# A change to a kernel

A Trainium2 kernel in raw Bass. Each change is traced through the code before it is run; then its result is given, and at the end why.

## The inputs

From the reference program:

~~~python
D_MODEL = 1024
BATCH = 1
SEQ = 512
DEPTH = 1
CTX_LEN = 256
GRID_W = 64
EPS = 1e-6
ATT_HEADS = 8
ATT_KV_HEADS = 2
ATT_GROUP = ATT_HEADS // ATT_KV_HEADS
HEAD_DIM = 128
ROPE_PAIRS_PER_AXIS = HEAD_DIM // 4
ROPE_THETA = 10000.0
Q_BLOCK = 128
GLA_HEADS = 4
GLA_DK = 64
GLA_DV = 128
GLA_RANK = 16
GLA_TAU = 16.0
GLA_CHUNK = 64
HY_WIDTH = 512
HY_ORDER = 2
HY_BANDS = 16
HY_EMB = 1 + 2 * HY_BANDS
HY_FFN = 64
HY_DECAY_SLOW = -math.log(1e-2) / 1.5
HY_DECAY_FAST = -math.log(1e-2) / 0.3
N_EXPERTS = 16
N_GROUPS = 4
EXPERTS_PER_GROUP = N_EXPERTS // N_GROUPS
TOP_K = 2
D_EXPERT = 512
N_BRANCH = 3
ATT_Q_W = ATT_HEADS * HEAD_DIM
ATT_KV_W = ATT_KV_HEADS * HEAD_DIM
GLA_K_W = GLA_HEADS * GLA_DK
GLA_V_W = GLA_HEADS * GLA_DV
KV_SPLITS = (ATT_KV_W, ATT_KV_W, GLA_K_W, GLA_V_W, 2 * GLA_RANK)
REST_SPLITS = (ATT_Q_W, GLA_K_W, GLA_V_W, 3 * HY_WIDTH, N_BRANCH * D_MODEL)
N_KV_COLS = sum(KV_SPLITS)
N_IN = N_KV_COLS + sum(REST_SPLITS)
N_MEM = 256
MEM_HEADS = 4
def setup_inputs(seed=0):
    out = dict(first_inputs(seed))
    for name, value in second_inputs(seed + 1).items():
        if name != "x":
            out[name + "_2"] = value
    return out
def setup_inputs(seed=0):
    import zlib
    import numpy as np
    out = dict(_drawn_inputs(seed))
    spreads = {}
    factors = {'ctx': 2.738,
     'q_norm_g': 6.952,
     'k_norm_g': 6.95,
     'gla_ba': 8.0,
     'gla_norm_g': 3.5,
     'hy_conv_b': 3.591,
     'hy_pos_b1': 7.25,
     'hy_sin_freq': 6.853,
     'hy_pos_b2': 8.0,
     'hy_decay': 3.036,
     'g_mix_2': 3.203,
     'b_gate_2': 25.126,
     'conv_b_2': 3.497,
     'b_rg_a_2': 57.53,
     'b_rg_x_2': 54.757,
     'rel_bias_2': 8.0,
     'g_mem_2': 8.0,
     'g_mlp_2': 4.635}
    for name, (base, spread) in spreads.items():
        noise = np.random.default_rng([zlib.crc32(name.encode()), seed]).standard_normal(out[name].shape)
        drawn = base * np.exp(spread * noise) if base else spread * noise
        out[name] = jnp.asarray(drawn.astype(out[name].dtype))
    for name, factor in factors.items():
        out[name] = (out[name] * factor).astype(out[name].dtype)
    return out
~~~

## The kernel

This version passes the check below. Parts that the changes do not touch are left out, as marked.

~~~python
from contextlib import ExitStack, contextmanager
import numpy as np
import concourse.bass as bass
from concourse import mybir
from concourse.alu_op_type import AluOpType as ALU
F32 = mybir.dt.float32
F32R = mybir.dt.float32r
ACT = mybir.ActivationFunctionType
AX = mybir.AxisListType
P = 128
D = 1024
KD = D // P
S = 512
NCTX = 256
ST = S // P
CT = NCTX // P
EPS = 1e-6
# ... lines 18 to 47 left out
        rows = w.shape[0]
# ... lines 49 to 69 left out
        self.ring, self.kb, self.slots, self.order = ring, kb, slots, {}
# ... lines 71 to 75 left out
    def after(self, n, count=1):
# ... lines 77 to 104 left out
class Core:
    def __init__(self, nc, ctx, T):
# ... lines 107 to 115 left out
        self.ident = ctx.enter_context(nc.sbuf_tensor("ident", [P, P], F32))
        self.ones = ctx.enter_context(nc.sbuf_tensor("ones", [P, P], F32))
        self.mods = ctx.enter_context(nc.sbuf_tensor("mods", [P, 96], F32))
        self.ps = ctx.enter_context(nc.psum_tensor("ps", [P, 8, 512], F32))
        self.router = ctx.enter_context(nc.sbuf_tensor("router", [P, (KD + 1) * NEXP + 2 * P], F32))
        self.banks = [[ctx.enter_context(nc.semaphore(f"sig{b}_{i}")) for i in range(NSIG)] for b in range(2)]
        self.loaded = ctx.enter_context(nc.semaphore("loaded"))
# ... lines 123 to 125 left out
    def loads(self, k):
        return self.load_base + 16 * k
    def signals(self, n):
        self.stage += 1
        self.idle = self.banks[(self.stage + 1) % 2]
        return self.banks[self.stage % 2][:n]
# ... lines 132 to 136 left out
    def region(self, low, high, dtype=F32):
        self.regions += 1
        kind = self.rounded if dtype == F32R else self.plain
        with self.nc.sbuf_tensor(f"region{self.regions}", [P, (high - low) * 256], dtype) as mem:
# ... lines 141 to 150 left out
    def at(self, kb, *dims):
        return self.find(self.plain, kb, dims)
# ... lines 153 to 166 left out
def chunk_products(K, pe, split, n, out, pairs, kt, start, stop, release=False, before=None):
# ... lines 168 to 172 left out
        ins = pe.matmul(out, l_hi, r_hi, start=(start and k == 0), stop=False)
# ... lines 174 to 176 left out
        ins = pe.matmul(out, l_lo, r_hi, start=False, stop=(stop and k == kt - 1))
# ... lines 178 to 184 left out
def accumulate(pe, out, pairs):
    for n, (l, r) in enumerate(pairs):
        last = pe.matmul(out, l, r, start=(n == 0), stop=(n == len(pairs) - 1))
    return last
# ... lines 189 to 191 left out
        ins = pe.matmul(out, w[:, k % 4, col:col + m], x[:, k, tokens], start=(k == 0), stop=(k == KD - 1))
    return ins
def split_products(pe, out, triples, before=None):
# ... lines 195 to 201 left out
def arrived(K, pe, n, count=2):
    for k in range(n, n + count):
        pe.wait_ge(K.ring.arrived[k % RING], K.ring.arrival(k))
def release(K, pe, count=2):
# ... lines 206 to 218 left out
        ins = pe.matmul(K.ps[32 * k:32 * k + 32, bank, :], K.sc[:, h * 4 + k, :], w[:, k, :], start=(h == 0),
                        stop=(h == 1))
# ... lines 221 to 223 left out
        ins = pe.matmul(K.ps[:, bank, at + 2 * c:at + 2 * c + 2], rows[:, c * P:(c + 1) * P], K.both, start=True,
                        stop=True)
    return ins
def mod_stage(K):
# ... lines 228 to 232 left out
    sc, rows = K.sc, K.at(64, 2, HALF)
    x_stats = NormStats(K, signals[0:4], K.xT, S, K.at(96, KD, S), K.rstd_x, 3)
    c_stats = NormStats(K, signals[4:8], K.hcT, NCTX, K.at(112, KD, NCTX), K.rstd_c, 4)
    with K.nc.Block() as block:
# ... lines 237 to 276 left out
        def _(pe):
            pe.wait_ge(act_ready, 2)
            pe.wait_ge(ident_in, 32)
            def turn(g):
                pe.wait_ge(rows_copied, g + 1)
                mod_turn(K, pe, rows[:, g % 2, :], 0, 8 * g).then_inc(turned, 1)
# ... lines 283 to 325 left out
        self.K, self.rows = K, K.at(kb, HALF)
        self.rows_copied, self.turned, self.added = signals[:3]
# ... lines 328 to 330 left out
        K, g = self.K, a // 4
# ... lines 332 to 346 left out
        K = self.K
# ... lines 348 to 360 left out
def mod_col(K, part, t, b=0):
# ... lines 362 to 365 left out
        self.K, self.x, self.n, self.sq, self.rstd = K, x, n, sq, rstd[:, 0:n]
# ... lines 367 to 379 left out
        act.activation(self.rstd, self.sum, ACT.Sqrt, bias=self.K.eps, scale=1.0 / D).then_inc(self.rooted, 1)
# ... lines 381 to 384 left out
    def __init__(self, K, signals, x, out, gain, shift, rstd, full=None):
        self.x, self.out, self.gain, self.shift, self.rstd, self.full = x, out, gain, shift, rstd, full
# ... lines 387 to 436 left out
def qk_stage(K):
# ... lines 438 to 443 left out
    rows, select, q_rec = K.at(129, S)[0:8], K.at(131, 16), K.at(131.25, 8 * ST)
# ... lines 445 to 460 left out
    with K.nc.Block() as block:
# ... lines 462 to 571 left out
        def _(act):
# ... lines 573 to 575 left out
            def square(j):
                ntok, gain, rotary = items[j][:3]
# ... lines 578 to 587 left out
            def root(j):
                ntok = items[j][0]
                m = rec[:, j % 2, 0:ntok]
                act.wait_ge(rec_done, j + 1)
                act.activation(m, m, ACT.Sqrt).then_inc(rstd_done, 1)
# ... lines 593 to 617 left out
            act.activation(rows, K.ps[0:8, 4, :], ACT.Copy).then_inc(rows_done, 1)
            act.wait_ge(scale_rec, 2)
            act.activation(q_scale, q_rec, ACT.Sqrt, scale=1.0 / P).then_inc(rows_done, 1)
            act.wait_ge(rows_done, 2)
        @block.vector
        def _(dve):
            def invert(j):
# ... lines 625 to 629 left out
                dve.tensor_scalar(m, K.ps[:, 4, 0:ntok], 1.0 / P, EPS, ALU.mult, ALU.add).then_inc(mean_done, 1)
                dve.wait_ge(mean_done, j + 1)
                dve.reciprocal(m, m).then_inc(rec_done, 1)
            def context_norm(j):
                ntok, gain, _, dest = items[j]
                dve.wait_ge(rstd_done, j + 1)
                dve.scalar_tensor_tensor(dest, K.ps[:, j % 4, 0:ntok], K.vec(gain), rec[:, j % 2, 0:ntok],
                                         ALU.mult, ALU.mult).then_inc(ctx_done, 1)
            def rotate(j):
                dest, q = items[j][3], rope_no[j]
                a, b = t1[:, q % 2, :], t2[:, q % 2, :]
                dve.wait_ge(gained, q + 1)
                dve.wait_ge(K.loaded, K.loads(3))
# ... lines 643 to 647 left out
                if j < NK:
                    dve.tensor_tensor(a, a, b, ALU.add).then_inc(added, 1)
                    dve.wait_ge(added, q + 1)
                    dve.wait_ge(rstd_done, j + 1)
# ... lines 652 to 668 left out
            dve.reciprocal(q_rec, q_rec).then_inc(scale_rec, 1)
# ... lines 670 to 672 left out
    K.load_base = K.loads(3)
def groups_stage(K, split, groups, issue, banks, beside=None, norms=None, first=(), leave=0):
# ... lines 675 to 677 left out
    norms, first = norms(others[7:13]) if norms else ((), first)
# ... lines 679 to 701 left out
    def bank(it):
        return K.ps[:, banks[it["no"] % NB], :]
    def empty(eng, name, g, kind):
        for it in groups[g].get(kind, ()):
            if it["eng"] == name:
                eng.wait_ge(*done[it["no"]])
                it["out"](eng, bank(it)).then_inc(act_out if name == "act" else dve_out, 1)
# ... lines 709 to 711 left out
    with K.nc.Block() as block:
# ... lines 713 to 729 left out
        def _(pe):
            for g, group in enumerate(groups):
                raw = group.get("raw", ())
                for h in range(2):
                    n = group["n"] + h
                    split.wait(pe, n)
                    for i, it in enumerate(group["items"]):
                        if h == 0:
                            free(pe, it)
                        before = (lambda k: norms[0].wait(pe, 4 * h + k)) if norms and g == 0 and i == 0 else None
# ... lines 740 to 777 left out
    K.load_base = K.loads(beside["loads"])
def put(eng, dest, rows=P, func=ACT.Copy, **kw):
# ... lines 780 to 790 left out
def channel_group_item(K, col, eng, dest, rows=P, **kw):
# ... lines 792 to 805 left out
def gla_project_stage(K):
# ... lines 807 to 822 left out
    def norms(signals):
        x = NormApply(K, signals[0:3], K.xT, (K.h_hi, K.h_lo), lambda t: K.gain1[:, t:t + 1], lambda t: mod_col(K, 0, t),
                      K.rstd_x, K.at(72, KD, S))
        c = NormApply(K, signals[3:6], K.hcT, K.hcT, lambda t: K.gain1c[:, t:t + 1], lambda t: mod_col(K, 0, t, 1),
# ... lines 827 to 829 left out
def gla_decay_work(K, signals, emptied):
    T = K.T
    L = S + NCTX
    *chains, z_done, kend_done, turned, copied, cleared = signals[:7]
    scratch = [[K.at(kb + 3 * i, L) for i in (0, 1, 2, 3, 2, 2)] for kb in (0, 56)]
    wa2, mask = K.at(88, 2, 256)[0:32], K.at(120, L)
    STEPS = 13
    kd = [0]
    def pool(pool):
        pool.memset(wa2, 0.0).then_inc(cleared, 1)
        pool.wait_ge(cleared, 1)
        for d in range(2):
            pool.dma_start(wa2[16 * d:16 * d + 16, d, :], T["gla_wa2"][d]).then_inc(K.loaded, 16)
        pool.dma_start(mask, T["k_scan"]).then_inc(K.loaded, 16)
    def z_of(u):
        return K.ps[:, 3 + 2 * (u % 2):5 + 2 * (u % 2), :].rearrange("p b n -> p (b n)")[:, 0:L]
    def decays(pe, pair):
        if pair == 0:
            pe.wait_ge(K.loaded, K.loads(3))
            for j in (0, 1):
                pe.wait_ge(*emptied[j])
        else:
            pe.wait_ge(copied, 2)
        for u in (pair, pair + 1):
            w = wa2[:, u // 2, u % 2 * P:(u % 2 + 1) * P]
            bank = 3 + 2 * (u % 2)
            pe.matmul(K.ps[:, bank, :], w, K.ga[0:32, 0:S], start=True, stop=True)
            pe.matmul(K.ps[:, bank + 1, 0:NCTX], w, K.ga[0:32, S:L], start=True, stop=True).then_inc(z_done, 1)
    def turn(pe, pair):
        for u in (pair, pair + 1):
            pe.wait_ge(chains[u % 2], (u // 2 + 1) * STEPS)
            for t in range(6):
                ins = pe.transpose(z_of(u)[:, t * P:(t + 1) * P], scratch[u % 2][5][:, t * P:(t + 1) * P],
                                   K.ident[:, :])
            ins.then_inc(turned, 1)
# ... lines 865 to 867 left out
    A, B, C, E, F, X = zip(*scratch)
# ... lines 869 to 881 left out
    def copy(act, pair):
        for u in (pair, pair + 1):
            act.wait_ge(turned, u + 1)
            act.activation(K.kend[:, :, u, :], z_of(u).rearrange("p (t c) -> p t c", c=P), ACT.Copy)\
                .then_inc(copied, 1)
    def last(act):
        copy(act, 2)
        for c in chains:
            act.wait_ge(c, 2 * STEPS)
        act.activation(K.tot[:, :, :], K.tot[:, :, :], ACT.Exp, scale=1 / 16).then_inc(copied, 1)
        act.wait_ge(copied, 5)
# ... lines 893 to 895 left out
    def sums(dve, u):
        d, (A, B, C, E, F, X) = u // 2, scratch[u % 2]
        if u >= 2:
            dve.wait_ge(turned, u - 1)
        step(dve, u, 3, lambda: dve.tensor_scalar(B, z_of(u), K.vec("gla_ba", u), 0.0, ALU.add, ALU.min))
        step(dve, u, 4, lambda: dve.tensor_tensor(C, B, A, ALU.subtract))
        step(dve, u, 5, lambda: dve.tensor_tensor_scan(E, mask, C, 0.0, ALU.mult, ALU.add))
        dve.wait_ge(chains[u % 2], u // 2 * STEPS + 6)
        dve.tensor_copy(K.tot[:, u, 0:8], E[:, 0:S].rearrange("p (c t) -> p c t", t=64)[:, :, 63])\
            .then_inc(kend_done, 1)
        dve.tensor_copy(K.tot[:, u, 8:9], E[:, L - 1:L]).then_inc(kend_done, 1)
        n = kd[0] = kd[0] + 2
        dve.wait_ge(kend_done, n)
        tl, tc = K.tot[:, u, 0:8].unsqueeze(2).broadcast_to([P, 8, 64]), K.tot[:, u, 8:9].broadcast_to([P, NCTX])
# ... lines 910 to 916 left out
        dve.tensor_tensor(c64(F), tl, c64(E), ALU.subtract).then_inc(kend_done, 1)
        kd[0] += 1
        dve.wait_ge(kend_done, kd[0])
        step(dve, u, 6, lambda: dve.tensor_tensor(F[:, S:L], tc, E[:, S:L], ALU.subtract))
    def scale(dve, u):
        p, (A, B, C, E, F, X) = u % 2, scratch[u % 2]
        step(dve, u, 10, lambda: dve.tensor_tensor(K.qdec[:, u, :], K.gq[:, p, :], A[:, 0:S], ALU.mult))
        step(dve, u, 11, lambda: dve.tensor_tensor(K.kinv[:, u, :], K.gk[:, p, 0:S], B[:, 0:S], ALU.mult))
        step(dve, u, 12, lambda: dve.tensor_tensor(X, K.gk[:, p, :], F, ALU.mult))
    def both(f, pair):
        def run(dve):
            if f is sums and pair == 0:
                dve.wait_ge(K.loaded, K.loads(3))
            if f is scale and pair == 0:
                for j in (2, 3, 4, 5, 6, 7):
                    dve.wait_ge(*emptied[j])
            for u in (pair, pair + 1):
                f(dve, u)
        return run
    def turn_and_decays(pe):
        turn(pe, 0)
        decays(pe, 2)
    def copy_and_logs(act):
        copy(act, 0)
        logs(act, 2)
    return {"loads": 3, "pool": pool,
            "pe": {(1, 0): lambda pe: decays(pe, 0), (3, 0): turn_and_decays, (4, 0): lambda pe: turn(pe, 2)},
            "act": {(1, 0): lambda act: logs(act, 0), (2, 0): lambda act: exps(act, 0), (3, 0): copy_and_logs,
                    (3, 1): lambda act: exps(act, 2), (4, 2): last},
            "dve": {(1, 0): both(sums, 0), (2, 1): both(scale, 0), (3, 0): both(sums, 2), (3, 2): both(scale, 2)}}
def c64(v):
# ... lines 948 to 970 stand in the diff
            sp.wait_ge(zeroed, 1)
            for e in range(NEXP):
                sp.dma_start(K.h_slots[1 + e * SLOTS:1 + (e + 1) * SLOTS, :], nothing).then_inc(cleared, 16)
# ... lines 974 to 1098 stand in the diff
    s_done, max_done, bias_done, exp_done, rec_done, normed, turned, copied, o_done, o_copied, *others = K.signals(24)
    beside = beside(others) if beside else None
    NB, NJ = heads * ST, nk // P
    Pb = K.at(tmp, 3, nk)
    PT = K.at(tmp + 3 * nk / 256, 2, NJ, S)
    st = K.at(tmp + 3 * nk / 256 + 2 * NJ * 2, 4, NB)
    with K.nc.Block() as block:
        @block.gpsimd
        def _(pool):
            if lead:
                beside.pool(pool)
            for n in first:
                split.low(K, pool, n)
        @block.sync
        def _(sp):
            K.start(sp)
            if issue is not None:
                K.ring.issue_until(sp, issue + RING)
        def sbank(a):
            return K.ps[:, 2 * (a % 2):2 * (a % 2) + 2, :].rearrange("p b n -> p (b n)")[:, 0:nk]
        def tbank():
            return K.ps[:, 4:6, :].rearrange("p b n -> p (b n)")[:, 0:nk].rearrange("p (j q) -> p j q", q=P)
        @block.tensor
        def _(pe):
            if lead:
                beside.lead_pe(pe)
            for a in range(NB + 3):
                if a < NB:
                    if a >= 2:
                        pe.wait_ge(exp_done, a - 1)
                    for cols, l, r in scores(a // ST, a % ST):
                        ins = pe.matmul(sbank(a)[:, cols], l, r, start=True, stop=True)
# ... lines 1131 to 1134 left out
                if 0 <= b < NB:
                    pe.wait_ge(normed, b + 1)
                    if b >= 1:
                        pe.wait_ge(copied, b)
                    for j in range(NJ):
                        ins = pe.transpose(tbank()[:, j, :], Pb[:, b % 3, j * P:(j + 1) * P], K.ident[:, :])
                    ins.then_inc(turned, 1)
                b = a - 3
                if b >= 0 and b % ST == ST - 1:
                    h = b // ST
                    pe.wait_ge(copied, b + 1)
                    if h >= 1:
                        pe.wait_ge(o_copied, h)
                    accumulate(pe, K.ps[:, 6, :], [(values(h, j), PT[:, h % 2, j, :]) for j in range(NJ)])\
                        .then_inc(o_done, 1)
        @block.scalar
        def _(act):
            if lead:
                beside.lead_act(act)
            for a in range(NB + 3):
                if a < NB:
                    act.wait_ge(bias_done, a + 1)
                    if a >= 3:
                        act.wait_ge(turned, a - 2)
                    act.activation(Pb[:, a % 3, :], sbank(a), ACT.Exp, bias=st[:, 1, a:a + 1],
                                   scale=scale if scales is None else scales[:, a:a + 1],
                                   accum_out=st[:, 2, a:a + 1]).then_inc(exp_done, 1)
# ... lines 1162 to 1164 left out
                if b >= 0 and b % ST == ST - 1:
                    h = b // ST
                    act.wait_ge(o_done, h + 1)
                    act.activation(dest(h), K.ps[:, 6, :], ACT.Copy).then_inc(o_copied, 1)
                if first and a in (NB - 3, NB - 1):
                    split.high(K, act, first[(a - NB + 3) // 2])
            act.wait_ge(o_copied, heads)
        @block.vector
        def _(dve):
            if lead:
                beside.lead_dve(dve)
            for a in range(NB + 2):
                if beside:
                    beside.dve(dve, a)
                if a < NB:
                    dve.wait_ge(s_done, a + 1)
                    dve.tensor_reduce(st[:, 0, a:a + 1], sbank(a), AX.X, ALU.max).then_inc(max_done, 1)
# ... lines 1182 to 1189 left out
                if 0 <= b < NB:
                    dve.wait_ge(exp_done, b + 1)
                    dve.reciprocal(st[:, 3, b:b + 1], st[:, 2, b:b + 1]).then_inc(rec_done, 1)
                    dve.wait_ge(rec_done, b + 1)
# ... lines 1194 to 1196 left out
                if b >= 0:
                    dve.wait_ge(turned, b + 1)
                    h = b // ST
                    if h >= 2:
                        dve.wait_ge(o_done, h - 1)
                    dve.tensor_copy(PT[:, h % 2, :, (b % ST) * P:(b % ST + 1) * P], tbank()).then_inc(copied, 1)
            if lead:
                beside.last_dve(dve)
def latent_attention_stage(K):
    def scores(h, i):
        q = K.qT[:, h, i * P:(i + 1) * P]
        return [(slice(0, S), q, K.kT[:, h // 4, 0:S]), (slice(S, S + NCTX), q, K.kT[:, h // 4, S:S + NCTX])]
    attention_stage(K, 8, S + NCTX, scores, lambda h, j: K.v[:, j, (h // 4) * P:(h // 4 + 1) * P],
                    lambda h: K.yattT[:, h, :], None, 100, scales=K.at(Q_SCALE_AT, 8 * ST),
                    beside=lambda signals: LaterMods(K, signals, 134), issue=K.ring.first("mod2") + 16,
# ... lines 1212 to 1217 left out
def hyena_project_stage(K):
    r = K.ring
    split = K.split1
    mm_done, mid_done, left_done, conv_done, turned, copied, filters_in, *others = K.signals(10)
# ... lines 1222 to 1231 left out
    with K.nc.Block() as block:
# ... lines 1233 to 1247 left out
        def _(pe):
            def turn(t):
                q = turn_no[t]
                pe.wait_ge(conv_done, t + 1)
                if q >= 2:
                    pe.wait_ge(copied, q - 1)
                for tt in range(ST):
                    ins = pe.transpose(K.ps[:, 4 + q % 2, tt * P:(tt + 1) * P], phase_tokens(y_of(t), tt), K.ident[:, :])
                ins.then_inc(turned, 1)
# ... lines 1257 to 1278 left out
        def _(act):
            def copy(t):
                q = turn_no[t]
                dest = K.x1 if t < 4 else K.z
                act.wait_ge(turned, q + 1)
                act.activation(dest[:, :, (t % 4) * P:(t % 4 + 1) * P],
                               K.ps[:, 4 + q % 2, :].rearrange("p (t c) -> p t c", c=P), ACT.Copy).then_inc(copied, 1)
            for g in range(NG):
# ... lines 1287 to 1289 left out
                for t in range(4 * g, 4 * g + 4):
                    act.wait_ge(*ended(t))
                    if g == 2:
                        act.wait_ge(turned, turn_no[t] - 3)
# ... lines 1294 to 1302 left out
            act.wait_ge(copied, 8)
# ... lines 1304 to 1315 left out
    K.load_base = K.loads(4)
class HiddenLayers:
    F = 64
    def __init__(self, K, signals):
        self.K, F = K, self.F
        self.mm_done, self.chain, self.sin_done = signals
        self.pos, self.w1, self.w2, self.cols = (K.at(104, S)[0:33], K.at(106, F)[0:33], K.at(106.25, F)[0:F],
                                                 K.at(106.5, 3)[0:F])
        self.a, self.b, self.c, self.h1 = (K.at(108 + 2 * i, S)[0:F] for i in range(4))
    def pool(self, pool):
        T = self.K.T
        for dst, src in ((self.pos, T["k_pos"]), (self.w1, T["hy_pos_w1"]), (self.w2, T["hy_pos_w2"]),
                         (self.cols, T["hy_cols"])):
            pool.dma_start(dst, src).then_inc(self.K.loaded, 16)
    def pe(self, pe, layer):
        K = self.K
        if layer == 0:
            pe.wait_ge(K.loaded, K.loads(4))
# ... lines 1334 to 1337 left out
    def dve(self, dve, layer):
        K, a, b, c, cols, chain = self.K, self.a, self.b, self.c, self.cols, self.chain
# ... lines 1340 to 1342 left out
        else:
            dve.wait_ge(K.loaded, K.loads(4))
# ... lines 1345 to 1370 left out
def hyena_stage(K):
# ... lines 1372 to 1375 left out
    c_zero, time, first, alternate, scale0, inv = hyena_views(K)
# ... lines 1377 to 1379 left out
    Z, F = K.at(96, 2, 4 * S), K.at(112, 2, 4 * S)
# ... lines 1381 to 1384 left out
    B_SUM, B_EDGE, B_D, B_A, B_C, B_B = 2, 3, 4, 5, 6, 7
# ... lines 1386 to 1398 left out
    with K.nc.Block() as block:
# ... lines 1400 to 1409 left out
        def _(pe):
# ... lines 1411 to 1418 left out
            def sums(o):
# ... lines 1420 to 1424 left out
                ins.then_inc(sum_done, 1)
            def group(kind, o, j, part):
# ... lines 1427 to 1445 left out
                bank = {"A": B_A, "B": B_B, "C": B_C, "D": B_D}[part]
# ... lines 1447 to 1455 left out
                accumulate(pe, K.ps[:, bank, :], pairs).then_inc(tr, 1)
# ... lines 1457 to 1753 left out
def merge_stage(K, name, split, branches, order, y_kb, mT, tmp, bias=None, gate=None, x_again=None):
# ... lines 1755 to 1757 left out
    stats = NormStats(K, stat_signals, K.xT, S, K.at(tmp, 4, S), K.rstd, 0)
# ... lines 1759 to 1763 left out
    before = [sum(kts[:o]) for o in range(4)]
# ... lines 1765 to 1782 left out
    with K.nc.Block() as block:
# ... lines 1784 to 1798 left out
        def _(pe):
# ... lines 1800 to 1820 left out
            for t in range(KD):
# ... lines 1822 to 1825 left out
                ins = chunk_products(K, pe, split, n0 + NO + t // 2, K.ps[:, 4 + t % 4, :], summed_columns(t % 2), KD,
                                     True, True, release=t % 2 == 0,
                                     before=None if t else lambda k: pe.wait_ge(m_lo_done, k + 1))
# ... lines 1829 to 1924 left out
def router_stage(K):
# ... lines 1926 to 1935 left out
    sc, mask, both_sel, both_rank = K.at(132, 64), K.at(132.5, 80), K.at(143, 80), K.at(143.5, 80)
# ... lines 1937 to 1942 left out
    key, first, spot, same = K.at(140, 64), K.at(140.25, NEXP), K.at(140.5, 2 * ST), K.at(141, 64)
# ... lines 1944 to 2138 left out
    K.load_base = K.loads(2 * ST)
def moe_stage(K):
# ... lines 2141 to 2146 left out
    order = moe_order()
    NC, AHEAD = len(order), 4
    at = {key: c for c, key in enumerate(order)}
# ... lines 2150 to 2152 left out
    rows = K.at(116, 2, D)
    silu, hid, y = K.at(140, 512), K.at(142, 512), K.at(144, 2, D)
    both = K.at(116, 4, 2, D)
# ... lines 2156 to 2402 left out
def moe_overflow_stage(K):
    T = K.T
    came, freed, gu_done, silu_done, up_done, hid_done, down_done, x_added = K.signals(8)
    FT = 4
# ... lines 2407 to 2479 left out
def lru_stage(K):
# ... lines 2481 to 2485 left out
    stats = NormStats(K, norm_signals[0:4], K.xT, S, K.at(92, 4, S), K.rstd, 5)
# ... lines 2487 to 2495 left out
    with K.nc.Block() as block:
# ... lines 2497 to 2512 left out
        def _(pe):
            def half(n, h, tiles, banks, sem, free):
                split.wait(pe, n + h)
                for i, t in enumerate(tiles):
                    if h == 0 and free(t):
                        pe.wait_ge(*free(t))
                    before = (lambda k: norm.wait(pe, 4 * h + k)) if n == n0 and i == 0 else None
# ... lines 2520 to 2708 left out
    rows = K.bias_rows
# ... lines 2710 to 2748 left out
class DilatedAttention:
    HEADS = 4
    def __init__(self, K, signals):
        self.K = K
# ... lines 2753 to 2759 left out
        self.stats = K.at(134, 3, self.NB * self.HEADS)
# ... lines 2761 to 2772 left out
    def at(self, h):
        return 2 * (h % 2) + h // 2
# ... lines 2775 to 2779 left out
    def scores(self, pe, b):
        K = self.K
        g, j = self.batches[b]
        n = P * self.blocks[b]
        if b >= 2:
            pe.wait_ge(self.biased, b - 1)
        for h in range(self.HEADS):
            c, rows = g * 2 + h // 2, slice(64 * (h % 2), 64 * (h % 2) + 64)
            out = K.ps[:, 2 * (b % 2) + h % 2, (h // 2) * n:(h // 2 + 1) * n]
            ins = pe.matmul(out, group_tokens(K.qd[rows, c, :], g, j), self.key_view(g, j, rows, c), start=True, stop=True)
        ins.then_inc(self.s_done, 1)
    def turn(self, pe, b):
        K = self.K
        pe.wait_ge(self.exp_done, (b + 1) * self.HEADS)
        for i in range(self.blocks[b]):
            u = self.first_block[b] + i
            if u >= 2:
                pe.wait_ge(self.copied, u - 1)
            for h in range(self.HEADS):
                ins = pe.transpose(K.ps[:, 4 + u % 2, h * P:(h + 1) * P],
                                   self.probs(b)[:, self.at(h), i * P:(i + 1) * P], K.ident[:, :])
            ins.then_inc(self.turned, 1)
    def values(self, pe, b):
        K = self.K
        g, j = self.batches[b]
        bank = 6 + b % 2
# ... lines 2806 to 2837 left out
        K = self.K
# ... lines 2839 to 2851 left out
    def empty(self, act, b):
        K = self.K
        g, j = self.batches[b]
        bank = 6 + b % 2
# ... lines 2856 to 2874 left out
    def maximum(self, dve, b):
        K = self.K
# ... lines 2877 to 2889 left out
        cols = slice(b * self.HEADS, (b + 1) * self.HEADS)
        dve.tensor_scalar(self.stats[:, 1, cols], self.stats[:, 0, cols], -1.0, None, ALU.mult).then_inc(self.neg_done, 1)
    def lead_dve(self, dve):
        K, NB = self.K, self.NB
# ... lines 2894 to 2940 left out
        K, tmp = self.K, self.tmp
# ... lines 2942 to 2957 left out
def mlp_stage(K):
# ... lines 2959 to 2963 left out
    stats = NormStats(K, signals[3:7], K.xT, S, K.at(144, 4, S), K.rstd, 2)
    UNITS, CH, FT = 8, 4, 4
# ... lines 2966 to 2979 left out
    with K.nc.Block() as block:
# ... lines 2981 to 3000 left out
        def _(pe):
            def unit(v, i):
# ... lines 3003 to 3005 left out
                for f in range(2 if v == 0 else 0, FT):
                    pe.wait_ge(prod_done, u * FT + f + 1)
                    ins = split_products(pe, K.ps[:, f % 2, :],
# ... lines 3009 to 3011 left out
                                         before=(lambda k: first_reads(v, i, k)) if f == 0 else None)
                    ins.then_inc(up_done, 1)
                spend(2)
                for t in range(KD):
# ... lines 3016 to 3019 left out
                    cols = slice((t % 4) * P, (t % 4 + 1) * P)
                    split_products(pe, K.ps[:, 4 + t % 2, :],
                                   [(part(c, 0)[:, k, cols], part(c, 1)[:, k, cols], hid_hi[:, k, :], hid_lo[:, k, :])
                                    for k in range(FT)],
                                   before=(lambda k: pe.wait_ge(hid_done, u * FT + k + 1)) if t == 0 else None)\
# ... lines 3025 to 3187 left out
    both = np.zeros((P, 2), f32)
# ... lines 3189 to 3221 left out
def build(nc, T, out, upto=99, debug=None):
    with ExitStack() as ctx:
        K = Core(nc, ctx, T)
        K.out = out
        K.sc = ctx.enter_context(nc.sbuf_tensor("silu_c", [P, KD, 32], F32))
        K.both = ctx.enter_context(nc.sbuf_tensor("both", [P, 2], F32))[:, :]
        g = ctx.enter_context(nc.sbuf_tensor("gains", [P, 24], F32))
        K.gain1, K.gain1c, K.gain2 = g[:, 0:8], g[:, 8:16], g[:, 16:24]
        K.lru_rate, K.eps = K.marks[:, 0:6], K.marks[:, 8:9]
        K.tot = ctx.enter_context(nc.sbuf_tensor("chunk_decay", [P, 4, 9], F32))
        K.rstd = ctx.enter_context(nc.sbuf_tensor("inverse_root", [P, S], F32))[:, :]
        K.hy_table = K.rstd[:, 0:272]
        K.over_list = ctx.enter_context(nc.sbuf_tensor("overflow_list", [1, NEXP + 1], mybir.dt.int32))
        K.gate_rows = nc.dram_tensor("gate_rows", (NEXP, S), F32).ap()
        K.h_slots = nc.dram_tensor("h_slots", (1 + NEXP * SLOTS, D), F32).ap()
        K.y_slots = nc.dram_tensor("y_slots", (1 + NEXP * SLOTS, D), F32).ap()
        index = ctx.enter_context(nc.sbuf_tensor("slot_index", [P, 4 * ST], mybir.dt.int32))
        K.put, K.take = index[:, 0:2 * ST], index[:, 2 * ST:4 * ST]
        plan_block1(K)
        K.bias_rows = nc.dram_tensor("bias_rows", (3, 4, NU), F32).ap()
# ... lines 3242 to 3348 left out
def rounded_h(K, kb=16):
    K.h_hi, K.h_lo = K.rounded_at(kb, KD, S), K.rounded_at(kb + 16, KD, S)
def block2_stages(K):
    K.qd, K.kd, K.vd, K.qm = K.at(80, 6, S), K.at(92, 6, S), K.at(104, 12, 256), K.at(116, 4, S)
    K.rg = K.at(124, 2, 6, P)
    K.hank0, K.hank1, K.hank2 = K.at(124, 4, 256), K.at(128, 4, P), K.at(130, 4, P)
    K.flip, K.pick = K.at(132.5, P), K.at(133, 256)[0:4]
# ... lines 3356 to 3374 left out
    K.hT = K.at(16, KD, S)
# ... lines 3376 to 3379 left out
    K.gv, K.og, K.qdec, K.kinv, K.kend = (K.at(72, 6, 512), K.at(84, 4, 512), K.at(92, 4, S), K.at(100, 4, S),
                                          K.at(108, 6, 4, P))
    K.gk, K.gq, K.ga, K.states = K.at(123, 2, 768), K.at(129, 2, S), K.at(133, 768), K.at(120, 4, 8, P)
    K.kT, K.v, K.qT = K.at(72, 2, S + NCTX), K.at(78, 6, 256), K.at(84, 8, S)
    K.hid = K.at(134, S)[0:64]
    K.rstd_x, K.rstd_c = K.at(90, S), K.at(92, NCTX)
# ... lines 3386 to 3403 left out
    K.h_rows, K.weight, K.memT = K.at(116, ST, D), K.at(152, 2 * ST), K.at(156, KD, NCTX)
# ... lines 3405 to 3418 left out
~~~

## The check

Each version is built for the chip and then run in the instruction-level simulator with its race detector on. The run must end, and the outputs must be finite and agree with the reference within bounds. A version can fail by a data race, a semaphore race, a deadlock, NaN or inf, wrong values, a read of memory that it has not written, or a refusal by the build. The simulator fills memory that was never written with NaN and refuses most reads of bytes that still belong to an earlier tile.

## Change 1, to the kernel above

~~~diff
--- before.py
+++ after.py
@@ -948,23 +948,36 @@
     return v[:, 0:S].rearrange("p (c t) -> p c t", t=64)
 def gla_chunk_stage(K):
     T = K.T
-    (cs_done, st_done, att_done, masked, o_done, sq_done, mean_done, rec_done, rstd_done, y_done, turned,
-     copied, init_done, zeroed, cleared) = K.signals(15)
+    (cs_done, started, scanned, att_done, masked, o_done, sq_done, sum_done, mean_done, rec_done, rstd_done, o_out,
+     gained, y_done, turned, copied, zeroed, cleared) = K.signals(18)
     NC = S // 64
     nothing = K.at(10, D)
     masks = K.at(0, 2, P)
     gain = K.at(1, P)
-    att = K.at(2, 2, 2, P)
-    ysq = K.at(4, 2, P)
-    o_sb = K.at(5, 2, 512)
-    stats = K.at(9, 3, 16)
+    ysq, o_sb = K.at(2, 512), K.at(4, 512)
+    stats = K.at(6, 3, 16)
+    att = K.at(64, 2, 4, 2 * P)
     states = K.states
+    def slot(u, c):
+        return c + 1 if u < 2 else NC - c
+    def bank(t):
+        return 4 + 2 * (t % 2)
+    def by_head(t, first):
+        return K.ps[:, bank(t):bank(t) + 2, first:first + 2 * P].rearrange("p r (q c) -> p q r c", c=P)
+    def heads(x):
+        return x.rearrange("p (q r c) -> p q r c", q=2, r=2)
+    def raw_state(rows, u, s):
+        return K.ps[rows, 2 * u + s % 2, (s // 2) * P:(s // 2 + 1) * P]
     with K.nc.Block() as block:
         @block.gpsimd
         def _(pool):
             pool.dma_start(masks, T["k_causal"].rearrange("d s q -> s d q")).then_inc(K.loaded, 16)
             pool.dma_start(gain, T["gla_norm_g"].broadcast_to([P, P])).then_inc(K.loaded, 16)
             K.split1.low(K, pool, K.ring.first("kv") + 1)
+            pool.wait_ge(K.loaded, K.loads(2))
+            for t in range(ST):
+                og = K.og[:, t, :].rearrange("p (h c) -> p h c", c=P)
+                pool.tensor_tensor(og, og, gain.unsqueeze(1).broadcast_to([P, 4, P]), ALU.mult).then_inc(gained, 1)
         @block.sync
         def _(sp):
             K.start(sp)
@@ -974,125 +987,138 @@
             for rows in (K.h_slots, K.y_slots):
                 sp.dma_start(rows[0:1, :], nothing[0:1, :]).then_inc(cleared, 16)
             sp.wait_ge(cleared, 16 * (NEXP + 2))
-        def order(d, c):
-            return c if d == 0 else NC - 1 - c
         @block.tensor
         def _(pe):
+            def chunk_states(u):
+                p = u % 2
+                for t in range(2):
+                    for h in range(2):
+                        rows, hv = slice(64 * h, 64 * h + 64), slice((2 * p + h) * P, (2 * p + h + 1) * P)
+                        pe.matmul(raw_state(rows, u, 0), K.kend[:, 4 + t, u, rows], K.gv[:, 4 + t, hv],
+                                  start=(t == 0), stop=(t == 1))
+                for i in range(NC // 2):
+                    for h in range(2):
+                        for c in (2 * i, 2 * i + 1):
+                            if slot(u, c) == NC:
+                                continue
+                            toks = slice(64 * (c % 2), 64 * (c % 2) + 64)
+                            rows, hv = slice(64 * h, 64 * h + 64), slice((2 * p + h) * P, (2 * p + h + 1) * P)
+                            ins = pe.matmul(raw_state(rows, u, slot(u, c)), K.kend[toks, c // 2, u, rows],
+                                            K.gv[toks, c // 2, hv], start=True, stop=True)
+                ins.then_inc(cs_done, 1)
+            def scores(t):
+                toks = slice(t * P, (t + 1) * P)
+                b = 2 * (t % 2)
+                if t >= 2:
+                    pe.wait_ge(masked, t - 1)
+                else:
+                    pe.wait_ge(scanned, (t + 1) * (NC - 1))
+                for p in range(2):
+                    for d in range(2):
+                        for r in range(2):
+                            rows, u = slice(64 * r, 64 * r + 64), 2 * d + p
+                            ins = pe.matmul(K.ps[:, b + r, (2 * p + d) * P:(2 * p + d + 1) * P], K.kinv[rows, u, toks],
+                                            K.qdec[rows, u, toks], start=True, stop=True)
+                ins.then_inc(att_done, 1)
+            def outputs(t):
+                pe.wait_ge(masked, t + 1)
+                if t == 0:
+                    pe.wait_ge(scanned, 4 * (NC - 1))
+                if t >= 2:
+                    pe.wait_ge(copied, t - 1)
+                for p in range(2):
+                    cols = slice(p * P, (p + 1) * P)
+                    for r in range(2):
+                        h = 2 * p + r
+                        for d in range(2):
+                            pe.matmul(K.ps[:, bank(t) + r, cols], att[:, t % 2, 2 * r + p, d * P:(d + 1) * P],
+                                      K.gv[:, t, h * P:(h + 1) * P], start=(d == 0), stop=False)
+                    for d in range(2):
+                        u = 2 * d + p
+                        for j in range(2):
+                            for r in range(2):
+                                rows, c = slice(64 * r, 64 * r + 64), 2 * t + j
+                                ins = pe.matmul(K.ps[64 * j:64 * j + 64, bank(t) + r, cols],
+                                                K.qdec[rows, u, 64 * c:64 * c + 64], states[rows, u, slot(u, c) - 1, :],
+                                                start=False, stop=(d == 1))
+                ins.then_inc(o_done, 1)
+            def turn(t):
+                pe.wait_ge(y_done, t + 1)
+                for h in range(4):
+                    first = 2 * P + (h // 2) * P
+                    ins = pe.transpose(K.ps[:, bank(t) + h % 2, first:first + P], K.og[:, t, h * P:(h + 1) * P],
+                                       K.ident[:, :])
+                ins.then_inc(turned, 1)
             for u in range(4):
-                d, p = u // 2, u % 2
-                b = 3 * (u % 2)
-                if u >= 2:
-                    pe.wait_ge(st_done, (u - 1) * NC)
-                for h in range(2):
-                    rows = slice(64 * h, 64 * h + 64)
-                    hv = slice((2 * p + h) * P, (2 * p + h + 1) * P)
-                    accumulate(pe, K.ps[rows, b + 2, 0:P],
-                               [(K.kend[:, 4 + t, u, rows], K.gv[:, 4 + t, hv]) for t in range(2)])
-                    for c in range(NC):
-                        toks = slice(64 * (c % 2), 64 * (c % 2) + 64)
-                        ins = pe.matmul(K.ps[rows, b + c % 2, (c // 2) * P:(c // 2 + 1) * P],
-                                        K.kend[toks, c // 2, u, rows], K.gv[toks, c // 2, hv], start=True, stop=True)
-                ins.then_inc(cs_done, 1)
-            def scores(a):
-                t, h = a // 4, a % 4
-                rows, toks = slice(64 * (h % 2), 64 * (h % 2) + 64), slice(t * P, (t + 1) * P)
-                if a >= 2:
-                    pe.wait_ge(masked, a - 1)
-                else:
-                    pe.wait_ge(st_done, 4 * NC)
-                for d in range(2):
-                    u = 2 * d + h // 2
-                    ins = pe.matmul(K.ps[:, a % 2, d * P:(d + 1) * P], K.kinv[rows, u, toks], K.qdec[rows, u, toks],
-                                    start=True, stop=True)
-                ins.then_inc(att_done, 1)
-            def outputs(a):
-                t, h = a // 4, a % 4
-                rows, toks = slice(64 * (h % 2), 64 * (h % 2) + 64), slice(t * P, (t + 1) * P)
-                hv = slice(h * P, (h + 1) * P)
-                pe.wait_ge(masked, a + 1)
-                if a >= 2:
-                    pe.wait_ge(y_done, a - 1)
-                out = K.ps[:, 2 + a % 2, 0:P]
-                for d in range(2):
-                    pe.matmul(out, att[:, a % 2, d, :], K.gv[:, t, hv], start=(d == 0), stop=False)
-                for d in range(2):
-                    u = 2 * d + h // 2
-                    for j in range(2):
-                        c = 2 * t + j
-                        before = c if d == 0 else NC - 1 - c
-                        ins = pe.matmul(K.ps[64 * j:64 * j + 64, 2 + a % 2, 0:P], K.qdec[rows, u, 64 * c:64 * c + 64],
-                                        states[rows, u, before, :], start=False, stop=(d == 1))
-                ins.then_inc(o_done, 1)
-            for a in range(17):
-                if a < 16:
-                    scores(a)
-                if a >= 1:
-                    outputs(a - 1)
-            for a in range(16):
-                t, h = a // 4, a % 4
-                if h == 0:
-                    pe.wait_ge(y_done, a + 4)
-                    if t >= 2:
-                        pe.wait_ge(copied, t - 1)
-                ins = pe.transpose(K.ps[:, 4 + t % 2, h * P:(h + 1) * P], K.og[:, t, h * P:(h + 1) * P], K.ident[:, :])
-                if h == 3:
-                    ins.then_inc(turned, 1)
+                chunk_states(u)
+            scores(0)
+            for t in range(ST):
+                if t + 1 < ST:
+                    scores(t + 1)
+                outputs(t)
+                if t >= 1:
+                    turn(t - 1)
+            turn(ST - 1)
         @block.scalar
         def _(act):
             K.split1.high(K, act, K.ring.first("kv") + 1)
-            for a in range(16):
-                act.wait_ge(o_done, a + 1)
-                act.activation(ysq[:, a % 2, :], K.ps[:, 2 + a % 2, 0:P], ACT.Square, accum_out=stats[:, 0, a:a + 1])\
+            def copy(t):
+                act.wait_ge(turned, t + 1)
+                act.activation(K.yglaT[:, :, t * P:(t + 1) * P].rearrange("p (q r) c -> p q r c", r=2), by_head(t, 2 * P), ACT.Copy)                    .then_inc(copied, 1)
+            for t in range(ST):
+                c = slice(4 * t, 4 * t + 4)
+                act.wait_ge(o_done, t + 1)
+                if t >= 1:
+                    act.wait_ge(sum_done, t)
+                act.activation(heads(ysq), by_head(t, 0), ACT.Square)\
                     .then_inc(sq_done, 1)
-                act.wait_ge(rec_done, a + 1)
-                act.activation(stats[:, 2, a:a + 1], stats[:, 1, a:a + 1], ACT.Sqrt).then_inc(rstd_done, 1)
-            for t in range(ST):
-                act.wait_ge(turned, t + 1)
-                act.activation(K.yglaT[:, :, t * P:(t + 1) * P],
-                               K.ps[:, 4 + t % 2, :].rearrange("p (h c) -> p h c", c=P), ACT.Copy).then_inc(copied, 1)
+                act.wait_ge(rec_done, t + 1)
+                act.activation(stats[:, 2, c], stats[:, 1, c], ACT.Sqrt).then_inc(rstd_done, 1)
+                if t >= 1:
+                    copy(t - 1)
+            copy(ST - 1)
             act.wait_ge(copied, ST)
         @block.vector
         def _(dve):
             dve.memset(nothing, 0.0).then_inc(zeroed, 1)
+            every = slice(0, P)
             for u in range(4):
-                d = u // 2
-                b = 3 * (u % 2)
                 dve.wait_ge(cs_done, u + 1)
-                dve.tensor_copy(states[:, u, 0, :], K.ps[:, b + 2, 0:P]).then_inc(init_done, 1)
-                dve.wait_ge(init_done, u + 1)
-                for s in range(NC):
-                    c = order(d, s)
-                    if s < NC - 1:
-                        dve.scalar_tensor_tensor(states[:, u, s + 1, :], states[:, u, s, :], K.tot[:, u, c:c + 1],
-                                                 K.ps[:, b + c % 2, (c // 2) * P:(c // 2 + 1) * P], ALU.mult, ALU.add)\
-                            .then_inc(st_done, 1)
-                        dve.wait_ge(st_done, u * NC + s + 1)
-                    else:
-                        dve.tensor_copy(stats[:, 0, 0:1], K.tot[:, u, 0:1]).then_inc(st_done, 1)
+                dve.tensor_copy(states[:, u, 0, :], raw_state(every, u, 0)).then_inc(started, 1)
+                dve.wait_ge(started, u + 1)
+                for s in range(1, NC):
+                    c = s - 1 if u < 2 else NC - s
+                    dve.scalar_tensor_tensor(states[:, u, s, :], states[:, u, s - 1, :], K.tot[:, u, c:c + 1],
+                                             raw_state(every, u, s), ALU.mult, ALU.add).then_inc(scanned, 1)
+                    dve.wait_ge(scanned, u * (NC - 1) + s)
             dve.wait_ge(K.loaded, K.loads(2))
-            def mask(a):
-                dve.wait_ge(att_done, a + 1)
-                if a >= 2:
-                    dve.wait_ge(o_done, a - 1)
-                dve.tensor_tensor(att[:, a % 2, :, :], K.ps[:, a % 2, 0:2 * P].rearrange("p (d q) -> p d q", q=P),
-                                  masks, ALU.mult).then_inc(masked, 1)
+            def mask(t):
+                b = 2 * (t % 2)
+                dve.wait_ge(att_done, t + 1)
+                if t >= 2:
+                    dve.wait_ge(o_done, t - 1)
+                dve.tensor_tensor(att[:, t % 2, :, :],
+                                  K.ps[:, b:b + 2, :].rearrange("p b n -> p (b n)").rearrange("p (a q) -> p a q", q=2 * P),
+                                  masks.rearrange("p d q -> p (d q)").unsqueeze(1).broadcast_to([P, 4, 2 * P]), ALU.mult)\
+                    .then_inc(masked, 1)
             mask(0)
-            for a in range(16):
-                t, h = a // 4, a % 4
-                if a + 1 < 16:
-                    mask(a + 1)
-                dve.wait_ge(sq_done, a + 1)
-                dve.tensor_scalar(stats[:, 1, a:a + 1], stats[:, 0, a:a + 1], 1.0 / P, EPS, ALU.mult, ALU.add)\
-                    .then_inc(mean_done, 1)
-                dve.wait_ge(mean_done, 2 * a + 1)
-                dve.reciprocal(stats[:, 1, a:a + 1], stats[:, 1, a:a + 1]).then_inc(rec_done, 1)
-                dve.wait_ge(rstd_done, a + 1)
-                o = o_sb[:, a % 2, 0:P]
-                dve.scalar_tensor_tensor(o, K.ps[:, 2 + a % 2, 0:P], stats[:, 2, a:a + 1], gain, ALU.mult, ALU.mult)\
-                    .then_inc(mean_done, 1)
-                dve.wait_ge(mean_done, 2 * a + 2)
-                og = K.og[:, t, h * P:(h + 1) * P]
-                dve.tensor_tensor(og, o, og, ALU.mult).then_inc(y_done, 1)
+            for t in range(ST):
+                c = slice(4 * t, 4 * t + 4)
+                if t + 1 < ST:
+                    mask(t + 1)
+                dve.wait_ge(sq_done, t + 1)
+                dve.tensor_reduce(stats[:, 0, c], ysq.rearrange("p (h c) -> p h c", c=P), AX.X, ALU.add).then_inc(sum_done, 1)
+                dve.wait_ge(sum_done, t + 1)
+                dve.tensor_scalar(stats[:, 1, c], stats[:, 0, c], 1.0 / P, EPS, ALU.mult, ALU.add).then_inc(mean_done, 1)
+                dve.wait_ge(mean_done, t + 1)
+                dve.reciprocal(stats[:, 1, c], stats[:, 1, c]).then_inc(rec_done, 1)
+                dve.wait_ge(rstd_done, t + 1)
+                dve.tensor_tensor(heads(o_sb), by_head(t, 0),
+                                  stats[:, 2, c].rearrange("p (q r) -> p q r", r=2).unsqueeze(3).broadcast_to([P, 2, 2, P]),
+                                  ALU.mult).then_inc(o_out, 1)
+                dve.wait_ge(o_out, t + 1)
+                dve.wait_ge(gained, t + 1)
+                dve.tensor_tensor(K.og[:, t, :], o_sb, K.og[:, t, :], ALU.mult).then_inc(y_done, 1)
     K.load_base = K.loads(2)
 def attention_stage(K, heads, nk, scores, values, dest, scale, tmp, beside=None, issue=None, split=None,
                     first=(), scales=None, lead=False):
~~~

### Trace

1. The diff, hunk by hunk.
 - Signals: 15 names become 18, adding `started`, `scanned`, `sum_done`, `o_out`, `gained`; `st_done` and `init_done` go.
 - Buffers: `ysq` is KB 2-4, `o_sb` 4-6, `stats` 6, `att` is 2x4x256 floats at 64-72. Helpers `slot`, `bank`, `by_head`, `heads`, `raw_state` are new.
 - gpsimd: four in-place products of `K.og` with `gain`.
 - tensor: chunk sums in banks 2u and 2u+1; scores in banks 0-3; outputs and transposes in banks 4-7, by 128-token tile t.
 - scalar: one Square per tile without accumulator, one Sqrt, and a delayed `copy`.
 - vector: scan over slots, one mask per tile, a reduction, a batched root, two products.

2. Names and space. The unpack holds 18 names and `signals(18)` returns 18; `attention_stage` takes 24 from the same bank, so there are enough. `nothing` is 10-14, clear of `stats`. `gv` starts at 72, where `att` ends. Is something live at 64-72? The decay scratch at 56 reaches 68, but it belongs to the previous stage. Where `yglaT` and the split's storage lie is left out, so that part rests on no printed line. No printed live buffer lies there.

3. Slots. Forward u: `slot(u, c)` = c+1, and the scan at s uses c = s-1. Thus s=1 uses chunk 0 and s=7 uses chunk 6; chunk 7 has slot 8 and is skipped. Backward: slot = 8-c, c = 8-s; s=1 uses chunk 7, s=7 uses chunk 1, and chunk 0 is skipped. State s sits in bank 2u+s%2, columns (s//2)*128, at most 384-511. Eight places fit exactly. `outputs` reads `slot(u, c) - 1`: forward c, backward 7-c, the same as the removed `before`.

4. Written bits in slot 0. The order is (t0,h0), (t0,h1), (t1,h0), (t1,h1). Does the start of h1 clear the bits of h0? The Trainium skill's PSUM page says a first matmul clears its bank only on the quadrants it writes; h0 covers partitions 0-63, h1 64-127. The second term of h0 therefore still adds. Later starts in that bank clear bits but not data, and slot 0 is complete by then.

5. Row tiles. The same page warns of two row tiles writing one bank and quadrant. Chunk matmuls take rows 64*(c%2). Forward: even c goes to slot c+1, the odd bank; odd c goes to the even bank. Backward: parity of 8-c equals parity of c. So each bank has one 64-row tile throughout. The K=128 matmuls of slot 0 precede 64-row ones in the even bank; they occupy all rows, including those of the follower, and the TensorE page gives matmul completion in program order. The warning concerns different tiles of one tiling mode, which these are not. `scores` uses rows 64r with bank b+r, and the `outputs` state terms use rows 64r with bank(t)+r: one row tile per bank again.

6. Chunk banks and the scan. All four u have disjoint banks, so the absence of a PE wait between them is harmless. DVE waits `cs_done` u+1, increments `started`, waits it, then waits each `scanned` at 7u+s. `scores(0)` waits 7: u=0 is finished, banks 0 and 1 are free. `scores(1)` waits 14: banks 2 and 3 are free. `outputs(0)` waits 28: banks 4-7 are free and all states are ready; `outputs(1)` follows that on PE.

7. Scores and mask layout. Score columns are (2p+d)*128 in bank b+r. Flattened in groups of 256, the index is 2r+p, holding d then q. `outputs` reads `att[..., 2 * r + p, d * P...]`, a match. The masks flatten as d then q and repeat four times. `att` t%2 is rewritten at t=2 after `o_done` 1, so its reader has finished. `scores(2)` waits `masked` 1, so DVE has finished with banks 0 and 1.

8. Output accumulation. For p=0, d=0 starts all 128 partitions on columns 0-127 of banks 4 and 5; d=1 and the state terms add. Then p=1 starts columns 128-255 and clears the bank's bits. Is p=0 still open? Its last terms with `stop=(d == 1)` were issued first, and nothing adds there later. Transposes occupy columns 256-511 and come after `y_done`, hence after both groups.

9. Queue order for deadlock. PE: s0, s1, o0, s2, o1, t0, s3, o2, t1, o3, t2, t3. DVE: mask 0, mask 1, tile 0, mask 2, tile 1, mask 3, tile 2, tile 3. ACT: square 0, root 0, square 1, root 1, copy 0, square 2 and so on.
 - First trip: mask 1 needs s1, before o0; tile 0 needs square 0, which needs o0. Closed.
 - Middle: o2 waits `copied` 1; copy 0 needs t0 and root 1; root 1 needs o1 and DVE tile 1; tile 1 stands behind mask 2, which needs s2. All precede o2 on PE.
 - s3 stands behind t0, which needs `y_done` 1 from tile 0. Mask 3 needs s3 and `o_done` 2, both available.
 - Last: o3 needs `masked` 4 and `copied` 2; copy 1 follows root 2 and t1. Then t3 needs `y_done` 4, and copy 3 needs `turned` 4. The chain ends.

10. Bank conflicts in 4-7. At tile t, ACT squares bank(t), then DVE reads it after `rstd_done`. `turn(t)` waits `y_done` t+1, after both reads. ACT's `copy(t)` reads it, and `outputs(t + 2)` waits `copied` t+1. While ACT copies bank(t-1), DVE reads at most bank(t) or banks 0-3. No pair shares a bank.

11. Head order. Head h=2q+r lies in bank+r, column q*128. `by_head` gives p q r c, and `heads` splits 512 as q, r, c: head order. `stats[:, 2, c]` as (q r) matches. The reduction over X of [P,4,128] gives four columns in h order. Transposes use first = 256+(h//2)*128 and bank h%2, read by `by_head(t, 2 * P)`, matching `yglaT` split as (q r). The patterns have three free dims; the DVE page names three 3-D patterns for tensor_tensor, and the SBUF page a 4-D layout. Partitions come from dim 0, and only one input is PSUM.

12. Single buffers. `ysq` is rewritten at t after `sum_done` t, after its reduction. `o_sb` has no second slot: is the read by product t-1 finished before the write at t? No PE path covers it. On DVE, however, mask, reduce, scalar and reciprocal stand between, and DVE waits `mean_done` t+1 from an instruction later than that read. The PSUM page calls the VectorE queue strict FIFO, so the reader has ended. `stats` columns are separate per tile, and `o_out` orders the read of `o_sb`.

13. Gain on gpsimd. Its `K.loaded` wait covers both DMAs. Each product covers one t, and DVE waits `gained` t+1 before reading `K.og`. Each core handles its own partitions, and all operands are SBUF, legal for GpSimd. The DMAs stay two, matching `K.loads(2)`. The product gain*gate*o*root is unchanged algebra.

14. Weighing. The riskiest accesses are `att` at 64-72, whose unseen neighbours are not settled by any printed line, and the reuse of `o_sb`, closed by `dve.wait_ge(mean_done, t + 1)`. The row-tile parity and the bank waits close. No fault was found, so the forecast is a pass.

Verdict before the run: it passes the check (chance of passing: 82 in 100).

### Result

The version passed the check. It also gave the right result on a Trainium2 chip.

## Why change 1 passed

A near version failed with a data race:

~~~text
PsumBankConflict: PSUM bank conflict (core 0): Activation READ(ps) and the earlier PE WRITE(ps) both use PSUM bank 4, partitions 0-31, and nothing orders them: the earlier instruction is PE instruction #570 and engine Activation is only synchronized with PE instructions through #560.
Prior Instruction I-1211 :  PE Matmult out=[dt.float32@ps_set+2176:[[4096, 128], [1, 128]]] in=[dt.float32@region4_set+512:[[16384, 128], [1, 128]], dt.float32@region3_set+5248:[[6144, 128], [1, 128]]] start_tensor_calc=False stop_tensor_calc=False tile_size=(128, 128) tile_position=(0, 0) 
[cut]
~~~

From that version to this one (the hunks that bear on the fault; 3 others are left out):

~~~diff
--- before.py
+++ after.py
@@ -961,4 +961,10 @@
     def slot(u, c):
         return c + 1 if u < 2 else NC - c
+    def bank(t):
+        return 4 + 2 * (t % 2)
+    def by_head(t, first):
+        return K.ps[:, bank(t):bank(t) + 2, first:first + 2 * P].rearrange("p r (q c) -> p q r c", c=P)
+    def heads(x):
+        return x.rearrange("p (q r c) -> p q r c", q=2, r=2)
     def raw_state(rows, u, s):
         return K.ps[rows, 2 * u + s % 2, (s // 2) * P:(s // 2 + 1) * P]
@@ -1020,19 +1026,18 @@
                     pe.wait_ge(scanned, 4 * (NC - 1))
                 if t >= 2:
-                    pe.wait_ge(o_out, t - 1)
-                cols = slice((t % 2) * P, (t % 2 + 1) * P)
-                for h in range(4):
-                    r, p = h % 2, h // 2
-                    for d in range(2):
-                        pe.matmul(K.ps[:, 4 + h, cols], att[:, t % 2, 2 * r + p, d * P:(d + 1) * P],
-                                  K.gv[:, t, h * P:(h + 1) * P], start=(d == 0), stop=False)
+                    pe.wait_ge(copied, t - 1)
                 for p in range(2):
+                    cols = slice(p * P, (p + 1) * P)
+                    for r in range(2):
+                        h = 2 * p + r
+                        for d in range(2):
+                            pe.matmul(K.ps[:, bank(t) + r, cols], att[:, t % 2, 2 * r + p, d * P:(d + 1) * P],
+                                      K.gv[:, t, h * P:(h + 1) * P], start=(d == 0), stop=False)
                     for d in range(2):
                         u = 2 * d + p
-                        for r in range(2):
-                            rows = slice(64 * r, 64 * r + 64)
-                            for j in range(2):
-                                c = 2 * t + j
-                                ins = pe.matmul(K.ps[64 * j:64 * j + 64, 4 + 2 * p + r, cols],
+                        for j in range(2):
+                            for r in range(2):
+                                rows, c = slice(64 * r, 64 * r + 64), 2 * t + j
+                                ins = pe.matmul(K.ps[64 * j:64 * j + 64, bank(t) + r, cols],
                                                 K.qdec[rows, u, 64 * c:64 * c + 64], states[rows, u, slot(u, c) - 1, :],
                                                 start=False, stop=(d == 1))
@@ -1066,11 +1071,10 @@
                 if t >= 1:
                     act.wait_ge(sum_done, t)
-                act.activation(ysq.rearrange("p (h c) -> p h c", c=P), K.ps[:, 4:8, (t % 2) * P:(t % 2 + 1) * P], ACT.Square)\
+                act.activation(heads(ysq), by_head(t, 0), ACT.Square)\
                     .then_inc(sq_done, 1)
                 act.wait_ge(rec_done, t + 1)
                 act.activation(stats[:, 2, c], stats[:, 1, c], ACT.Sqrt).then_inc(rstd_done, 1)
-                if t >= 2:
-                    copy(t - 2)
-            copy(ST - 2)
+                if t >= 1:
+                    copy(t - 1)
             copy(ST - 1)
             act.wait_ge(copied, ST)
~~~

The easiest place to break is PE writing one tile's outputs while ACT or DVE still reads the previous tile's. PE runs `outputs(0)`, `scores(2)`, `outputs(1)` with no wait on ACT's Square of tile 0. Only the bank choice separates them: `return 4 + 2 * (t % 2)` puts tile 0 in banks 4-5 and tile 1 in 6-7. Reuse at t=2 is held by `pe.wait_ge(copied, t - 1)`, and `copy(t)` on ACT follows `turn(t)`, which waits for `y_done`, so all readers are finished.

The near version wrote `K.ps[:, 4 + h, cols]`, alternating columns instead of banks. The message's PE write at `ps_set+2176` is 2048+128: bank 4, columns 128-255. The operand offset 512 fits `K.gv` at t=1, h=0, and 5248 fits `att` at t=1, d=1. So PE was in `outputs(1)`. The ACT read is likely Square of tile 0 over `K.ps[:, 4:8, ...]`, synchronised only through `o_done` 1. The eight score matmuls plus d=0 and d=1 fit #560 to #570.

The columns were disjoint. The deciding rule is in the message and in the Trainium skill's PSUM page: two engines may not touch one bank and quadrant unordered, whatever the columns.

The trace in hindsight. The forecast was right. Step 10 decided it, with step 6 freeing banks 4-7 and step 9 placing `outputs(1)` before `turn(0)`. Step 12 is false on one trip: "mask, reduce, scalar and reciprocal stand between"; at t=3 `if t + 1 < ST` skips the mask, so only reduce, scalar and reciprocal do. Its closing wait on `mean_done` still holds. Step 1 lists "a batched root" under vector: DVE runs a batched reciprocal there, and the root is ACT's Sqrt; nothing later rests on this. Step 2 rested on left-out lines for what lives at 64-72; the clean simulator and chip results settle that doubt for this run. Slots, waits 7, 14 and 28, and score layout recount correctly.

To carry over. When per-head PSUM outputs are batched into per-tile ones, check that the next tile's matmuls go to other banks than those ACT and DVE still read, since alternating columns inside a bank is no double buffer.
